# A change to a kernel

A Trainium2 kernel in raw Bass. Each change is traced through the code before it is run; then its result is given, and at the end why.

## The inputs

From the reference program:

~~~python
D_MODEL = 1024
BATCH = 1
SEQ = 256
DEPTH = 1
MEM_LEN = 256
D_MIX = D_MODEL
D_RWKV = D_MIX // 2
D_CONV = D_MIX - D_RWKV
RWKV_HEAD = 64
RWKV_HEADS = D_RWKV // RWKV_HEAD
CONV_WIDTH = 31
DECAY_LORA = 64
AAA_LORA = 64
MV_LORA = 32
GATE_LORA = 128
XA_HEADS = 4
XA_HEAD_DIM = D_MODEL // XA_HEADS
D_FF = -(-8 * D_MODEL // (3 * 256)) * 256
RMS_EPS = 1e-6
LN_EPS = 1e-5
GN_EPS = 64e-5
DECAY_SCALE = math.exp(-0.5)
N_RWKV_COLS = 3 * D_RWKV + DECAY_LORA + AAA_LORA + GATE_LORA
N_IN_FIRST = 2 * D_CONV + N_RWKV_COLS
N_IN_REST = N_IN_FIRST + MV_LORA
DEPTH_2 = 2
N_MIXERS = 2
N_A_LAYERS = (DEPTH_2 + N_MIXERS - 1) // N_MIXERS
N_B_LAYERS = DEPTH_2 // N_MIXERS
ATTN_HEAD_DIM = 128
ATTN_HEADS = D_MODEL // ATTN_HEAD_DIM
MOBA_BLOCK = 256
MOBA_TOPK = 3
Q_CHUNK = 128
ROPE_THETA = 10000.0
SSM_EXPAND = 2
SSM_D_INNER = SSM_EXPAND * D_MODEL
SSM_HEAD_DIM = 64
SSM_HEADS = SSM_D_INNER // SSM_HEAD_DIM
SSM_GROUPS = 8
SSM_HEADS_PER_GROUP = SSM_HEADS // SSM_GROUPS
def setup_inputs(seed=0):
    out = dict(first_inputs(seed))
    for name, value in second_inputs(seed + 1).items():
        if name != "x":
            out[name + "_2"] = value
    return out
def setup_inputs(seed=0):
    import zlib
    import numpy as np
    out = dict(_drawn_inputs(seed))
    spreads = {}
    factors = {'conv_ln_b': 3.551,
     'k_k': 7.281,
     'lnx_b': 4.956,
     'ffn1_norm_2': 3.38,
     'ffn2_norm_2': 3.835,
     'attn_q_norm_2': 8.0,
     'attn_k_norm_2': 8.0,
     'ssm_conv_b_2': 4.496,
     'ssm_norm_2': 8.103}
    for name, (base, spread) in spreads.items():
        noise = np.random.default_rng([zlib.crc32(name.encode()), seed]).standard_normal(out[name].shape)
        drawn = base * np.exp(spread * noise) if base else spread * noise
        out[name] = __import__('jax').numpy.asarray(drawn.astype(out[name].dtype))
    for name, factor in factors.items():
        out[name] = (out[name] * factor).astype(out[name].dtype)
    return out
~~~

## The kernel

This version passes the check below. Parts that the changes do not touch are left out, as marked.

~~~python
import math
from collections import namedtuple
from contextlib import ExitStack
import concourse.bass as bass
from concourse import mybir
F32 = mybir.dt.float32
F32R = mybir.dt.float32r
I32 = mybir.dt.int32
ALU = mybir.AluOpType
ACT = mybir.ActivationFunctionType
AX = mybir.AxisListType
P = 128
T = 256
TT = T // P
D = 1024
KC = D // P
FF = 2816
NB = FF // 256
HD = 64
CK = 64
NCK = T // CK
G = 8
R = 3
H = 4
LOOP = 12
# ... lines 26 to 32 stand in the diff
    FIRST[_name] = _n
    _n += _count
NSLOTS = _n
PCOLS = [("gain", 80), ("ssm_norm", 16), ("mu", 14), ("w0", 4), ("a0", 4), ("k_k", 4), ("k_a", 4), ("r_k", 4),
         ("lnx_g", 4), ("lnx_b", 4), ("conv_w", 124), ("conv_b", 4), ("ln_g", 4), ("ln_b", 4),
         ("sconv_w", 128), ("sconv_b", 32), ("wa_up", 512), ("g_up", 512), ("w_dt", 256)]
PROWS = [("q_gain", 128), ("k_gain", 128), ("dt_bias", 32), ("a_log", 32),
         ("d_skip", 32)]
CCOLS = [("ident", 128), ("pair", 128), ("ones", 128), ("upper", 128), ("future", 128),
         ("s_lt_t", 64), ("s_le_t", 64), ("eye64", 64), ("off1T", 64), ("off", 384), ("inv_freq", 64), ("zeros", 64)]
def offsets(table):
    at, out = 0, {}
    for name, width in table:
        out[name] = (at, width)
        at += width
    return out, at
PAT, NP_ = offsets(PCOLS)
RAT, NR_ = offsets(PROWS)
CAT, NC_ = offsets(CCOLS)
def build_program(nc, W, cols, rows, post_gains, consts, x_in, mem_in, pos_in, out):
    with ExitStack() as ctx:
# ... lines 54 to 60 left out
        h_hi = sb("h_hi", KC * T, F32R)[:].rearrange("p (c t) -> p c t", c=KC)
        h_lo = sb("h_lo", KC * T, F32R)[:].rearrange("p (c t) -> p c t", c=KC)
# ... lines 63 to 81 left out
        PS = ctx.enter_context(nc.psum_tensor("PS", [P, 8, 512], F32))
        def pc(name, i=0, n=1):
            at = PAT[name][0] + i
            return ptab[:, at:at + n]
        def row(name):
            at, w = RAT[name]
            return rtab[:, at:at + w]
        def cn(name, i=0, n=None):
            at, w = CAT[name]
            n = w if n is None else n
            return ctab[:, at + i:at + i + n]
        ident = cn("ident")
# ... lines 94 to 130 left out
        RU, U = v_f[:, 0:512], v_f[:, 512:1024]
# ... lines 132 to 153 left out
        xsT = xsT_r.rearrange("p (c t) -> p c t", c=16)
        y_s = xsT_r.rearrange("p (t d) -> p t d", t=TT)
        bcT = region(o, 4096).rearrange("p (c t) -> p c t", c=16); o += 4096
        xtok_r = region(o, 4096); o += 4096
        xtok = xtok_r.rearrange("p (t d) -> p t d", t=TT)
        z_r = region(o, 4096); o += 4096
        z_s = z_r.rearrange("p (t d) -> p t d", t=TT)
        Btok = region(o, 1024).rearrange("p (g n) -> p g n", g=G); o += 1024
# ... lines 162 to 168 left out
        junk = region(o, 256); o += 256
# ... lines 170 to 172 left out
        dta_r, dt_, dte, aexp = sm(64), sm(64), sm(64), sm(32)
        dta = dta_r.rearrange("p (t h) -> p t h", t=TT)
        nacs, dec0, eacs = sm(64), sm(32), sm(32)
        cvar, cstd, crstd, bst, bag = sm(2), sm(2), sm(2), sm(12), sm(4)
        ymean, ynvar, ynstd, ynrstd = sm(16), sm(16), sm(16), sm(16)
        ysms, ysstd, ysr = sm(16), sm(16), sm(16)
# ... lines 179 to 193 left out
        S = namedtuple("Signals", NAMES)(*[sem(n) for n in NAMES])
        loaded = [sem(f"loaded{r}") for r in range(R)]
        def done(eng, name, slot, i=0):
            eng.wait_ge(S.half_done, LOOP * i + 2 * (FIRST[name] + slot) + 2)
        def ffn_half(f, kind, b):
            at = {"G": 3 * b - 1 if b else 0, "U": 3 * b if b else 1, "D": 3 * b + 4 if b < NB - 1 else 32}[kind]
# ... lines 200 to 203 left out
        def _(pool):
# ... lines 205 to 247 left out
            pool.wait_ge(S.rows_loaded, 16)
            pool.wait_ge(S.sT_ready, 10)
# ... lines 250 to 252 left out
            def gate(n):
# ... lines 254 to 256 left out
                tt(y, y, z_s[:, t, g * 256:(g + 1) * 256], ALU.mult).then_inc(S.g_yev, 1)
# ... lines 258 to 295 left out
        def _(pe):
            mm = nc.tensor.matmul
            def norm(k, src=xn):
                pe.wait_ge(S.xn_ready, 4 * k + 2)
                for c in range(KC):
                    if c == 2:
                        pe.wait_ge(S.xn_ready, 4 * k + 4)
                    for t in range(TT):
                        at = c % 2 * 256 + t * P
# ... lines 305 to 311 left out
            def feat_half(n, bank, j, i=0, normed=None):
                pe.wait_ge(S.lo_ready, LOOP * i + n + 1)
                for c in range(KC):
                    if normed is not None and c % 2 == 0:
                        pe.wait_ge(S.hT_ready, 8 * normed + c + 2)
# ... lines 317 to 320 left out
            def feat_slot(n, bank, i=0, normed=None):
                feat_half(n, bank, 0, i, normed)
                feat_half(n + 1, bank, 1, i)
            def rows_half(n, hi, lo, bank, start, stop, i=0, last_of_x=False):
                pe.wait_ge(S.lo_ready, LOOP * i + n + 1)
                for t in range(TT):
                    ts = slice(t * P, (t + 1) * P)
# ... lines 328 to 334 left out
            def rows_matrix(name, bank, n=4, first=0, normed=None, last_of_x=False):
                for j in range(2 * n):
                    if normed is not None:
                        pe.wait_ge(S.hT_ready, 8 * normed + j + 1)
                    rows_half(2 * (FIRST[name] + first) + j, h_hi[:, j % KC, :], h_lo[:, j % KC, :], bank, j == 0,
                              j == 2 * n - 1, 0, last_of_x and j == 2 * n - 1)
# ... lines 341 to 362 left out
            def attention(a, src_q, src_k, src_v, dtiles, first, causal):
# ... lines 364 to 379 left out
                def transposed(h):
                    pe.wait_ge(S.prob_ready, 4 * a + h + 1)
                    for m in range(2):
                        for t in range(TT):
                            if causal and m > t:
                                continue
                            at = m * T + t * P
# ... lines 387 to 389 left out
                def output(h):
                    pe.wait_ge(S.probT_ready, 4 * a + h + 1)
                    for j in range(dtiles):
                        c = (first + h) * dtiles + j
                        o_ = h * dtiles + j
                        at = o_ % 2 * T
# ... lines 396 to 409 left out
            for n in range(11):
# ... lines 411 to 413 left out
                if n == 2:
                    pe.wait_ge(S.lora_ready, 3)
                    for q, rows_ in enumerate((slice(0, 64), slice(64, 128))):
                        for c in range(4):
                            at = PAT["wa_up"][0] + c * P
# ... lines 419 to 534 left out
            for c in range(4):
                for t in range(TT):
                    at = c % 2 * T + t * P
# ... lines 538 to 540 left out
            def mixed_rows(js):
                for j in js:
                    pe.wait_ge(S.yf_ready, [1, 1, 1, 1, 2, 2, 3, 3][j])
                    rows_half(2 * FIRST["w_out"] + j, h_hi[:, j, :], h_lo[:, j, :], 0, j == 0, j == 7, 0, j == 7)
            mixed_rows(range(4))
            pe.wait_ge(S.yn_ready, 2)
            for c in range(4):
                for t in range(TT):
                    at = c % 2 * T + t * P
                    last = nc.tensor.transpose(PS[:, 4 + c // 2, at:at + P], Y[:, t, c * P:(c + 1) * P], ident)
# ... lines 551 to 554 left out
            for n in range(4):
                if n == 0:
                    pe.wait_ge(S.hT_ready, 16)
                if n >= 2:
                    pe.wait_ge(S.kmT_ready, n - 1)
                feat_slot(2 * (FIRST["km"] + n), 4 + n % 2)
            pe.wait_ge(S.x_part, 4)
            rows_matrix("vm", 0)
# ... lines 563 to 565 left out
            for n in range(4):
                feat_slot(2 * (FIRST["wq"] + n), n, 0, None if n else 2)
# ... lines 568 to 570 left out
            rows_matrix("wo", 4, last_of_x=True)
# ... lines 572 to 576 left out
            rows_matrix("q", 0, normed=5)
            rows_matrix("k", 4)
            pe.wait_ge(S.qk_evac, 4)
            rows_matrix("v", 0)
            for q, src in enumerate((q_r, k_r)):
# ... lines 582 to 586 left out
                s3 = src.rearrange("p (t d) -> p t d", t=TT)
                for h in range(8):
                    for t in range(TT):
                        at = h % 2 * T + t * P
                        last = nc.tensor.transpose(PS[:, 4 + h // 2, at:at + P], s3[:, t, h * P:(h + 1) * P], ident)
                last.then_inc(S.qkT_done, 1)
            pe.wait_ge(S.qkT_ready, 8)
            pe.wait_ge(S.v_ready, 4)
            pe.wait_ge(S.rounded_ready, 1)
            attention(1, qT, kT2, v2, 1, 0, True)
            pe.wait_ge(S.o_ready, 6)
            attention(2, qT, kT2, v2, 1, 4, True)
            pe.wait_ge(S.o_ready, 8)
            rows_matrix("attn_o", 4, last_of_x=True)
            norm(6)
            ffn(2)
# ... lines 603 to 645 stand in the diff
                if n >= 2:
                    pe.wait_ge(S.g_lt, n - 1)
                    pe.wait_ge(S.g_w, n - 1)
                mm(PS[:, b, :], ident_r, future_r.unsqueeze(1).broadcast_to([P, 4, P]), start=True, stop=False)
                for r in range(4):
                    h = 4 * g + r
                    for part in (dta_hi, dta_lo):
                        mm(PS[:, b, r * P:(r + 1) * P], part[:, t, h:h + 1].broadcast_to([P, P]), upper_r,
                           start=False, stop=r == 3 and part is dta_lo)
                mm(PS[:, 2 + b, 0:P], bcT[:, g, t * P:(t + 1) * P], bcT[:, 8 + g, t * P:(t + 1) * P],
                   start=True, stop=True).then_inc(S.g_cb, 1)
            def back(n):
                g, t, b = n // 2, n % 2, n % 2
                if t == 0:
# ... lines 660 to 662 left out
                    mm(PS[:, 6, 0:256], Btok[:, g, :], xdec[:, g % 2, :], start=True, stop=True).then_inc(S.g_st, 1)
                else:
# ... lines 665 to 667 left out
                    mm(PS[:, 7, 0:256], bcT[:, 8 + g, P:T], stT[:, g % 2, :], start=True, stop=True)
# ... lines 669 to 672 left out
                for r in range(4):
                    last = mm(PS[:, 4 + b, r * 64:(r + 1) * 64], Wd[:, b, r, :], xdt[:, b, r * 64:(r + 1) * 64],
# ... lines 675 to 677 left out
            for n in range(2 * G):
                if n + 1 < 2 * G:
                    front(n + 1)
                back(n)
            def out_transposes(n):
                pe.wait_ge(S.ysn_ready, 2 * n + 2)
                for j in range(2):
                    for t in range(TT):
                        c = 2 * n + j
                        last = nc.tensor.transpose(PS[:, n % 4, j * T + t * P:j * T + (t + 1) * P],
                                                   y_s[:, t, c * P:(c + 1) * P], ident)
# ... lines 689 to 691 left out
            for n in range(8):
                pe.wait_ge(S.ysT_ready, 2 * n + 2)
                for j in range(2):
                    c = (2 * n + j) % KC
                    rows_half(2 * (FIRST["ssm_out"] + n) + j, h_hi[:, c, :], h_lo[:, c, :], 4, n == 0 and j == 0,
# ... lines 697 to 702 left out
        def _(act):
            A = nc.scalar.activation
            cursor = [0]
            def split(last, i=0):
                while cursor[0] <= min(last, 2 * NSLOTS - 1):
                    n = cursor[0]
                    if n % 2 == 0:
                        act.wait_ge(loaded[n // 2 % R], i * (16 * LOOP // 2 // R) + 16 * (n // 2 // R + 1))
                    if n >= H:
                        act.wait_ge(S.half_done, LOOP * i + n - H + 1)
                    A(w_hi[:, n % H, :], raw[:, n % (2 * R), :], ACT.Copy).then_inc(S.hi_ready, 1)
                    cursor[0] += 1
            def when_done(name, slot):
                split(2 * (FIRST[name] + slot) + 4)
                done(act, name, slot)
            def warm_sqrt():
                A(warm, warm, ACT.Sqrt)
            def stats(k, src=X, parts=0):
# ... lines 721 to 728 left out
                A(std, ms, ACT.Sqrt).then_inc(S.std_ready, 1)
# ... lines 730 to 737 left out
            def ysquare(k, bank, name, slot):
                for t in range(TT):
# ... lines 740 to 743 left out
                    for h in range(2):
                        A(xn[:, t, h * 512:(h + 1) * 512], PS[:, bank + 2 * t + h, :], ACT.Square,
                          accum_out=yssq[:, 2 * t + h:2 * t + h + 1]).then_inc(S.yssq_ready, 1)
                act.wait_ge(S.yms_ready, k + 1)
                A(ystd, yms, ACT.Sqrt).then_inc(S.ystd_ready, 1)
            def ffn(f):
                def silu(b, i=0, ii=0):
# ... lines 751 to 755 left out
                    A(sg[:, b % 2, :], PS[:, 4 + 2 * (b % 2), :], ACT.Silu).then_inc(S.silu_ready, 1)
# ... lines 757 to 770 left out
            def attention(a, scale, causal):
                def exps(h):
                    act.wait_ge(S.nmax_ready, 4 * a + h + 1)
                    for t in range(TT):
                        keys, s = (P if causal and t == 0 else T), 2 * h + t
                        last = A(prob[:, s, 0:keys], PS[:, h, t * T:t * T + keys], ACT.Exp, bias=nmax[:, s:s + 1],
                                 scale=scale, accum_out=psum_[:, s:s + 1])
# ... lines 778 to 790 left out
            act.dma_start(rtab[:], rows.broadcast_to([P, NR_])).then_inc(S.rows_loaded, 16)
# ... lines 792 to 801 left out
            for n in range(11):
# ... lines 803 to 808 left out
                elif n < 9:
                    A(glu[:, (n - 7) * 512:(n - 6) * 512], PS[:, n % 4, :], ACT.Copy).then_inc(S.pin_ready, 1)
# ... lines 811 to 816 left out
                if n == 2:
# ... lines 818 to 822 left out
                    for c in range(4):
                        A(decay[:, c * T:(c + 1) * T], PS[:, 4 + c // 2, c % 2 * T:(c % 2 + 1) * T], ACT.Sigmoid,
                          bias=pc("w0", c))
                    for c in range(4):
                        last = A(a_f[:, c * T:(c + 1) * T], PS[:, 6 + c // 2, c % 2 * T:(c % 2 + 1) * T], ACT.Sigmoid,
                                 bias=pc("a0", c))
                    last.then_inc(S.a_ready, 1)
                    act.wait_ge(S.a_ready, 1)
                    A(invP, decay, ACT.Exp, scale=DECAY).then_inc(S.decay_ready, 1)
                    act.wait_ge(S.decay_ready, 1)
                    A(decay, decay, ACT.Exp, scale=-DECAY).then_inc(S.decay_ready, 1)
                if n == 4:
                    act.wait_ge(S.g_done, 1)
                    A(g_f, PS[:, 6:8, :].rearrange("p a b -> p (a b)"), ACT.Copy).then_inc(S.g_ready, 1)
                if n == 5:
                    act.wait_ge(S.kkmax_ready, 1)
                    A(tmp, tmp, ACT.Sqrt).then_inc(S.kk_std, 1)
            split(25)
            act.wait_ge(S.tok_done, 1)
            for i, (bank, dst, t) in enumerate(((0, V_t, 0), (1, V_t, 1), (2, K_t, 0), (3, K_t, 1),
                                                (6, B_t, 0), (7, B_t, 1))):
                if i % 2 == 0:
                    A(dst[:, t, :], PS[:, bank, :], ACT.Copy).then_inc(S.tok_ready, 1)
            act.wait_ge(S.ang_ready, 1)
            A(trig, trig, ACT.Sin).then_inc(S.trig_ready, 1)
            for lv in range(5):
                for t in range(TT):
                    act.wait_ge(S.invq_done, 2 * lv + t + 1)
                    A(Qis[t], PS[:, 3 * t, :], ACT.Copy).then_inc(S.invq_ready, 1)
            for g in range(NCK):
                t, cp = g // 2, 64 * (g % 2)
                act.wait_ge(S.ru_done, g + 1)
                A(RU[cp:cp + 64, :], PS[cp:cp + 64, 0, :], ACT.Copy).then_inc(S.ru_ready, 1)
                act.wait_ge(S.u_done, g + 1)
                A(U[cp:cp + 64, :], PS[cp:cp + 64, 1, :], ACT.Copy).then_inc(S.u_ready, 1)
                act.wait_ge(S.yc_done, g + 1)
                A(Y[cp:cp + 64, t, :], PS[cp:cp + 64, 2, :], ACT.Copy).then_inc(S.yc_ready, 1)
            act.wait_ge(S.cvar_ready, 1)
            A(cstd, cvar, ACT.Sqrt).then_inc(S.cstd_ready, 1)
            act.wait_ge(S.cnT_done, 1)
            for c in range(4):
                A(YF[:, c, :], PS[:, 6 + c // 2, c % 2 * T:(c % 2 + 1) * T], ACT.Silu, bias=pc("ln_b", c),
                  scale=pc("ln_g", c)).then_inc(S.convY_ready, 1)
            act.wait_ge(S.convY_ready, 4)
            A(h_hi[:, 0:4, :], YF[:, 0:4, :], ACT.Copy).then_inc(S.yf_hi, 1)
            act.wait_ge(S.ynvar_ready, 1)
            A(ynstd, ynvar, ACT.Sqrt).then_inc(S.ynstd_ready, 1)
            split(2 * FIRST["w_out"] + 5)
            for n in range(2):
                cs = slice(4 + 2 * n, 6 + 2 * n)
                act.wait_ge(S.yT_ready, n + 1)
                A(h_hi[:, cs, :], YF[:, cs, :], ACT.Copy).then_inc(S.yf_hi, 1)
# ... lines 875 to 878 left out
            warm_sqrt()
            split(2 * (FIRST["w_out"] + 3) + 4)
            to_h(1)
            ysquare(0, 0, "w_out", 3)
            for n in range(4):
                when_done("km", n)
                A(kmT[:, 2 * n:2 * n + 2, :], PS[:, 4 + n % 2, :].rearrange("p (c t) -> p c t", c=2), ACT.Copy)\
# ... lines 886 to 888 left out
            when_done("vm", 3)
            for b in range(4):
                A(vm[:, b // 2, b % 2 * 512:(b % 2 + 1) * 512], PS[:, b, :], ACT.Copy).then_inc(S.vm_ready, 1)
            to_h(2)
            for n in range(4):
                when_done("wq", n)
                A(qT[:, 2 * n:2 * n + 2, :], PS[:, n, :].rearrange("p (c t) -> p c t", c=2), ACT.Copy)\
                    .then_inc(S.qT_ready, 1)
            attention(0, 1.0 / 16, False)
            def outputs(a, first, banks):
                for n in range(banks):
                    act.wait_ge(S.o_done, [0, 4, 6][a] + n + 1)
                    A(h_hi[:, first + 2 * n:first + 2 * n + 2, :], PS[:, n, :].rearrange("p (c t) -> p c t", c=2),
                      ACT.Copy).then_inc(S.o_hi, 1)
            outputs(0, 0, 4)
            warm_sqrt()
            split(2 * (FIRST["wo"] + 3) + 4)
# ... lines 906 to 912 left out
            for q, (dst, bank) in enumerate(((q_r, 0), (k_r, 4))):
                when_done("qk"[q], 3)
                for b in range(4):
                    A(dst[:, b * 512:(b + 1) * 512], PS[:, bank + b, :], ACT.Copy).then_inc(S.qk_evac, 1)
                act.wait_ge(S.qk_evac, 4 * (q + 1))
                A(rt1, dst, ACT.Square).then_inc(S.qk_sq, 1)
                act.wait_ge(S.qk_ms, q + 1)
                A(qkstd[:, q * 16:(q + 1) * 16], qkms[:, q * 16:(q + 1) * 16], ACT.Sqrt).then_inc(S.qk_std, 1)
            when_done("v", 3)
            for b in range(4):
                A(v2[:, b // 2, b % 2 * 512:(b % 2 + 1) * 512], PS[:, b, :], ACT.Copy).then_inc(S.v_ready, 1)
            split(2 * FIRST["attn_o"] + 3)
            for q, dst in enumerate((qT, kT2)):
                act.wait_ge(S.qkT_done, q + 1)
                for n in range(4):
                    A(dst[:, 2 * n:2 * n + 2, :], PS[:, 4 + n, :].rearrange("p (c t) -> p c t", c=2), ACT.Copy)\
                        .then_inc(S.qkT_ready, 1)
            for half in range(2):
                attention(1 + half, 128 ** -0.5, True)
                outputs(1 + half, 4 * half, 2)
            warm_sqrt()
            split(2 * FIRST["attn_o"] + 11)
            norm(6)
            ffn(2)
# ... lines 937 to 953 stand in the diff
                A(dst, ctmp[:, c // 2 % 4, c % 2 * T:(c % 2 + 1) * T], ACT.Silu).then_inc(S.xbc_ready, 1)
            for n in range(16):
                when_done("xbc", n)
                if n >= 4:
                    act.wait_ge(S.xbc_ready, 2 * n - 6)
                for j in range(2):
# ... lines 960 to 986 stand in the diff
                act.wait_ge(S.g_cb, n + 1)
                if n >= 2:
                    act.wait_ge(S.g_w, n - 1)
                for r in range(4):
                    h = 4 * g + r
                    last = A(LT[:, b, r, :], PS[:, b, r * P:(r + 1) * P], ACT.Exp,
                             bias=nacs[:, t * 32 + h:t * 32 + h + 1])
                last.then_inc(S.g_lt, 1)
                if t == 0:
                    act.wait_ge(S.g_st, g + 1)
                    if g >= 2:
                        act.wait_ge(S.g_y, n - 2)
# ... lines 999 to 1010 stand in the diff
                    split(2 * FIRST["ssm_out"] + c - KC + 4)
                    act.wait_ge(S.half_done, 2 * FIRST["ssm_out"] + c - KC + 1)
                A(h_hi[:, c % KC, :], PS[:, c // 2 % 4, c % 2 * T:(c % 2 + 1) * T], ACT.Copy,
                  scale=pc("ssm_norm", c)).then_inc(S.ysT_hi, 1)
            warm_sqrt()
            split(2 * FIRST["ssm_out"] + 18)
            norm(9)
            ffn(4)
        @block.vector
        def _(dve):
            v = nc.vector
            steps = [0]
            def step(ins):
                steps[0] += 1
                ins.then_inc(S.dve_step, 1)
                dve.wait_ge(S.dve_step, steps[0])
            cursor = [0]
            def split(last, i=0):
                while cursor[0] <= min(last, 2 * NSLOTS - 1):
                    n = cursor[0]
                    dve.wait_ge(S.hi_ready, LOOP * i + n + 1)
                    v.tensor_tensor(w_lo[:, n % H, :], raw[:, n % (2 * R), :], w_hi[:, n % H, :].bitcast(F32),
                                    ALU.subtract).then_inc(S.lo_ready, 1)
                    cursor[0] += 1
            def when_done(name, slot):
                split(2 * (FIRST[name] + slot) + 4)
                done(dve, name, slot)
            def stats(k, src=X, dst=xn):
                dve.wait_ge(S.ssq_ready, 4 * (k + 1))
                step(v.tensor_tensor(ms, ssq[:, 0:4:2], ssq[:, 1:4:2], ALU.add))
                v.tensor_scalar(ms, ms, 1.0 / D, 1e-6, ALU.mult, ALU.add).then_inc(S.ms_ready, 1)
                dve.wait_ge(S.std_ready, k + 1)
                step(v.reciprocal(rstd, std))
                for hs in (slice(0, 256), slice(256, 1024)):
                    for t in range(TT):
                        v.tensor_scalar(dst[:, t, hs], src[:, t, hs], rstd[:, t:t + 1], None, ALU.mult)\
                            .then_inc(S.xn_ready, 1)
            def to_h(k):
                for c in range(KC):
                    dve.wait_ge(S.hT_hi, 8 * k + c // 2 * 2 + 2)
                    v.scalar_tensor_tensor(h_lo[:, c, :], PS[:, 4 + c // 2, c % 2 * T:(c % 2 + 1) * T],
                                           pc("gain", 8 * k + c), h_hi[:, c, :].bitcast(F32), ALU.mult, ALU.subtract)\
                        .then_inc(S.hT_ready, 1)
            def norm(k, after=None):
                stats(k)
                if after:
                    split(2 * (FIRST[after[0]] + after[1]) + 4)
                to_h(k)
            def ynorm(k, bank):
                dve.wait_ge(S.yssq_ready, 4 * (k + 1))
                step(v.tensor_tensor(yms, yssq[:, 0:4:2], yssq[:, 1:4:2], ALU.add))
                v.tensor_scalar(yms, yms, 1.0 / D, 1e-6, ALU.mult, ALU.add).then_inc(S.yms_ready, 1)
                dve.wait_ge(S.ystd_ready, k + 1)
                step(v.reciprocal(yrstd, ystd))
                dve.wait_ge(S.gain_loaded, 16 * (k + 1))
                parts = [(t, slice(h * 512, (h + 1) * 512), bank + 2 * t + h) for t in range(TT) for h in range(2)]
# ... lines 1067 to 1070 left out
                for n, (t, hs, b) in enumerate(parts):
# ... lines 1072 to 1075 left out
                    v.tensor_tensor(X[:, t, hs], X[:, t, hs], xn[:, t, hs], ALU.add).then_inc(S.x_part, 1)
                    dve.wait_ge(S.x_part, 4 * k + n + 1)
            residuals = [0]
            def residual(bank, factor, name, slot):
# ... lines 1080 to 1084 left out
                for t in range(TT):
                    if t:
                        done(dve, name, slot)
                    for h in range(2):
                        hs = slice(h * 512, (h + 1) * 512)
                        v.scalar_tensor_tensor(X[:, t, hs], PS[:, bank + 2 * t + h, :], factor, X[:, t, hs],
                                               ALU.mult, ALU.add).then_inc(S.x_part, 1)
# ... lines 1092 to 1154 left out
            v.tensor_copy(upper_r, cn("upper")).then_inc(S.rounded_ready, 1)
# ... lines 1156 to 1196 left out
            v.scalar_tensor_tensor(invP, newton, 2.0, invP, ALU.add, ALU.mult).then_inc(S.invP_ready, 1)
# ... lines 1198 to 1215 left out
            for i, (bank, dst, t) in enumerate(((0, V_t, 0), (1, V_t, 1), (2, K_t, 0), (3, K_t, 1),
                                                (6, B_t, 0), (7, B_t, 1))):
                if i % 2 == 1:
                    v.tensor_copy(dst[:, t, :], PS[:, bank, :]).then_inc(S.tok_ready, 1)
# ... lines 1220 to 1257 left out
            for t in range(TT):
# ... lines 1259 to 1267 left out
                v.tensor_tensor(heads(RBT), grams(6, 0), m24(cn("s_le_t")), ALU.mult).then_inc(S.gram_ready, 1)
# ... lines 1269 to 1272 left out
                v.tensor_tensor(h8(Loff), h8(NL), b8(cn("off", 64, 64)), ALU.mult).then_inc(S.inv_ready, 1)
# ... lines 1274 to 1297 left out
            def head_stats(t):
                ts, sq = slice(8 * t, 8 * t + 8), sqr[:, t * 512:(t + 1) * 512].rearrange("p (h d) -> p h d", h=8)
# ... lines 1300 to 1313 left out
            v.tensor_scalar(cvar, bag[:, 1:4:2], 1e-5, None, ALU.add).then_inc(S.cvar_ready, 1)
# ... lines 1315 to 1325 left out
            v.tensor_scalar(ynvar, ynvar, 1.0 / 64, 64e-5, ALU.mult, ALU.add).then_inc(S.ynvar_ready, 1)
# ... lines 1327 to 1352 left out
            when_done("wq", 3)
            def outputs(a, first, banks):
                for n in range(banks):
                    dve.wait_ge(S.o_hi, [0, 4, 6][a] + n + 1)
                    cs = slice(first + 2 * n, first + 2 * n + 2)
                    v.tensor_tensor(h_lo[:, cs, :], PS[:, n, :].rearrange("p (c t) -> p c t", c=2),
                                    h_hi[:, cs, :].bitcast(F32), ALU.subtract).then_inc(S.o_ready, 1)
            attention(0, 1.0 / 16, False)
            outputs(0, 0, 4)
            when_done("wo", 3)
# ... lines 1363 to 1365 left out
            when_done("ffn0", 32)
# ... lines 1367 to 1370 left out
            dve.wait_ge(S.rows_loaded, 16)
            norm(5, ("ffn1", 32))
            hd = lambda ap: ap.rearrange("p (s d) -> p s d", s=16)
            for q in range(2):
                when_done("qk"[q], 3)
                dve.wait_ge(S.qk_sq, q + 1)
                qs = slice(q * 16, (q + 1) * 16)
                step(v.tensor_reduce(qkms[:, qs], hd(rt1), AX.X, ALU.add))
                v.tensor_scalar(qkms[:, qs], qkms[:, qs], 1.0 / 128, 1e-6, ALU.mult, ALU.add).then_inc(S.qk_ms, 1)
            for q, (src, gain) in enumerate(((q_r, "q_gain"), (k_r, "k_gain"))):
                split(2 * FIRST["v"] + 3 + q)
                dve.wait_ge(S.qk_std, q + 1)
                qs = slice(q * 16, (q + 1) * 16)
                step(v.reciprocal(qkr[:, qs], qkstd[:, qs]))
                step(v.tensor_tensor(hd(src), hd(src), qkr[:, qs].unsqueeze(2).broadcast_to([P, 16, 128]), ALU.mult))
                v.tensor_tensor(hd(src), hd(src), row(gain).unsqueeze(1).broadcast_to([P, 16, 128]), ALU.mult)\
                    .then_inc(S.qk_normed, 1)
                dve.wait_ge(S.qk_normed, q + 1)
                s4 = src.rearrange("p (t h d) -> p t h d", t=TT, h=8)
                w1 = rt1.rearrange("p (t h d) -> p t h d", t=TT, h=8)
                for t in range(TT):
                    cos = tr[:, 1, t, :].unsqueeze(1).broadcast_to([P, 8, 64])
                    split(cursor[0] if cursor[0] < 2 * FIRST["attn_o"] + 4 else 0)
# ... lines 1394 to 1398 left out
                v.tensor_tensor(hs_(src, 0), hs_(rt1, 0), hs_(rt2, 0), ALU.subtract)
                v.tensor_tensor(hs_(src, 64), hs_(rt1, 64), hs_(rt2, 64), ALU.add).then_inc(S.qk_roped, 1)
            split(2 * FIRST["attn_o"] + 3)
            attention(1, 128 ** -0.5, True)
            outputs(1, 0, 2)
            attention(2, 128 ** -0.5, True)
            outputs(2, 4, 2)
            residual(4, 1.0, "attn_o", 3)
            norm(6, ("attn_o", 3))
            ffn(2)
            residual(0, 0.5, "ffn2", 32)
            norm(7, ("ffn2", 32))
# ... lines 1411 to 1433 stand in the diff
                ps = PS[:, 4 + c // 2 % 4, c % 2 * T:(c % 2 + 1) * T]
                dst = ctmp[:, c // 2 % 4, c % 2 * T:(c % 2 + 1) * T]
                for back in (1, 2):
                    step(v.scalar_tensor_tensor(dst[:, back:T], ps[:, 0:T - back], pc("sconv_w", (3 - back) * 32 + c),
                                                dst[:, back:T], ALU.mult, ALU.add))
                v.scalar_tensor_tensor(dst[:, 3:T], ps[:, 0:T - 3], pc("sconv_w", c), dst[:, 3:T], ALU.mult,
                                       ALU.add).then_inc(S.conv4_ready, 1)
            dve.wait_ge(S.dta_ready, 1)
# ... lines 1442 to 1447 stand in the diff
            b4 = lambda ap: ap.unsqueeze(2).broadcast_to([P, 4, 64])
            def finish(n):
                g, t, b = n // 2, n % 2, n % 2
                gs = slice(g * 256, (g + 1) * 256)
                y = y_s[:, t, gs]
                dve.wait_ge(S.g_y, n + 1)
                dve.wait_ge(S.g_dx, n + 1)
                last = v.tensor_tensor(y, dx[:, b, :], PS[:, 4 + b, 0:256], ALU.add)
                if t:
                    step(last)
# ... lines 1458 to 1463 stand in the diff
                    dve.wait_ge(S.g_y, n - 1)
                dve.wait_ge(S.g_lt, n + 1)
                v.tensor_tensor(Wd[:, b, :, :], LT[:, b, :, :], PS[:, 2 + b, 0:P].unsqueeze(1).broadcast_to([P, 4, P]),
# ... lines 1467 to 1483 stand in the diff
                v.scalar_tensor_tensor(h_lo[:, c % KC, :], PS[:, c // 2 % 4, c % 2 * T:(c % 2 + 1) * T],
                                       pc("ssm_norm", c), h_hi[:, c % KC, :].bitcast(F32), ALU.mult, ALU.subtract)\
                    .then_inc(S.ysT_ready, 1)
            residual(4, 1.0, "ssm_out", 7)
            norm(9, ("ssm_out", 7))
            ffn(4)
            residual(0, 0.5, "ffn4", 32)
def constants():
    import numpy as np
    c = np.zeros((P, NC_), np.float32)
    def put(name, value):
        at, width = CAT[name]
        c[:, at:at + width] = np.asarray(value, np.float32).reshape(P, width)
    i, j = np.arange(P)[:, None], np.arange(P)[None, :]
    s, t = i % CK, np.arange(CK)[None, :]
    put("ident", i == j)
    put("pair", i // HD == j // HD)
    put("ones", np.ones((P, P)))
    put("upper", i <= j)
    put("future", np.where(j < i, -1e30, 0.0))
# ... lines 1504 to 1509 left out
    put("off", np.stack([off(s, t, 2 ** lv) for lv in range(6)], 1))
    put("inv_freq", np.broadcast_to(np.float32(10000.0) ** (-np.arange(64, dtype=np.float32) / np.float32(64)), (P, 64)))
    return c
def kernel(**inputs):
    import numpy as np
    import concourse.bacc as bacc
    from concourse.bass_utils import run_bass_kernel_spmd
    a = {name: np.asarray(value) for name, value in inputs.items()}
    def feat(w):
        n = w.shape[1] // 256
        return w.reshape(KC, P, n, 2, P).transpose(2, 1, 3, 0, 4).reshape(n, P, 2048)
    def rows(w):
        n = w.shape[0] // 256
        return w.reshape(n, 2, P, 1024).transpose(0, 2, 1, 3).reshape(n, P, 2048)
    def ffn(gate, up, down):
        g, u, d = feat(gate), feat(up), rows(down)
        order = [g[0], u[0]]
        for b in range(1, NB):
            order += [g[b], u[b], d[b - 1]]
        return np.stack(order + [d[NB - 1]])
    wi = a["w_in_first"]
    w_in = np.concatenate([wi[:, D + 1536:], wi[:, D + 512:D + 1024], wi[:, D:D + 512], wi[:, D + 1024:D + 1536],
                           wi[:, :D]], 1)
    wkv, gu, qkv, win2 = a["wkv"][0], a["w_gu"][0], a["attn_w_qkv_2"][0], a["ssm_w_in_2"][0]
    def ffn2(which, i):
        return ffn(a[f"ffn{which}_w_gate_2"][i], a[f"ffn{which}_w_up_2"][i], a[f"ffn{which}_w_down_2"][i])
    parts = {"w_in": feat(w_in), "km": feat(wkv[:, :D]), "vm": rows(wkv[:, D:]), "w_out": rows(a["w_out"][0]),
# ... lines 1537 to 1544 stand in the diff
        return w.reshape(-1, P).T
    g = a["norm_gains"][0]
    f1, mx, f2 = a["ffn1_norm_2"], a["mix_norm_2"], a["ffn2_norm_2"]
    gains = [g[0], a["mem_norm_g"], g[2], g[4], f1[0], mx[0], f2[0], f1[1], mx[1], f2[1]]
    wa = np.concatenate([a["w_up"][0], a["a_up"][0]], 0)
    wdt = win2[:, 6144:].reshape(KC, P, 32).transpose(1, 0, 2).reshape(P, 256)
    values = {"gain": col(np.concatenate(gains)), "ssm_norm": col(a["ssm_norm_2"][0]), "mu": col(a["mu_first"]),
              "w0": col(a["w0"][0]), "a0": col(a["a0"][0]), "k_k": col(a["k_k"][0]), "k_a": col(a["k_a"][0]),
              "r_k": col(a["r_k"][0].reshape(-1)), "lnx_g": col(a["lnx_g"][0]), "lnx_b": col(a["lnx_b"][0]),
              "conv_w": col(a["conv_w"][0].reshape(-1)), "conv_b": col(a["conv_b"][0]), "ln_g": col(a["conv_ln_g"][0]),
              "ln_b": col(a["conv_ln_b"][0]), "sconv_w": col(a["ssm_conv_w_2"][0].reshape(-1)),
              "sconv_b": col(a["ssm_conv_b_2"][0]), "wa_up": wa, "g_up": a["g_up"][0], "w_dt": wdt}
    cols = np.ascontiguousarray(np.concatenate([values[n] for n, _ in PCOLS], 1))
    rvals = {"q_gain": a["attn_q_norm_2"][0], "k_gain": a["attn_k_norm_2"][0],
             "dt_bias": a["ssm_dt_bias_2"][0], "a_log": a["ssm_a_log_2"][0], "d_skip": a["ssm_d_2"][0]}
    rws = np.concatenate([rvals[n] for n, _ in PROWS])[None, :]
    arrays = {"W": W, "cols": cols, "rows": rws, "post_gains": np.ascontiguousarray(g[1::2]), "consts": constants(),
              "x": np.ascontiguousarray(a["x"][0]),
              "mem": np.ascontiguousarray(a["mem"][0]),
              "pos": np.ascontiguousarray(a["positions_2"][0].reshape(TT, P).T.astype(np.int32))}
# ... lines 1565 to 1570 left out
~~~

## The check

Each version is built for the chip and then run in the instruction-level simulator with its race detector on. The run must end, and the outputs must be finite and agree with the reference within bounds. A version can fail by a data race, a semaphore race, a deadlock, NaN or inf, wrong values, a read of memory that it has not written, or a refusal by the build. The simulator fills memory that was never written with NaN and refuses most reads of bytes that still belong to an earlier tile.

## Change 1, to the kernel above

~~~diff
--- before.py
+++ after.py
@@ -26,7 +26,7 @@
 DECAY = math.exp(-0.5)
 STREAM = [("w_in", 11), ("w_out", 4), ("km", 4), ("vm", 4), ("wq", 4), ("wo", 4), ("ffn0", 33), ("ffn1", 33),
           ("q", 4), ("k", 4), ("v", 4), ("attn_o", 4), ("ffn2", 33), ("ffn3", 33),
-          ("z", 8), ("xbc", 16), ("ssm_out", 8), ("ffn4", 33)]
+          ("xbc", 16), ("z", 8), ("ssm_out", 8), ("ffn4", 33)]
 FIRST = {}
 _n = 0
 for _name, _count in STREAM:
@@ -603,43 +603,46 @@
             norm(7)
             ffn(3)
             norm(8)
-            pe.wait_ge(S.hT_ready, 72)
-            for t in range(TT):
-                for c in range(KC):
-                    ts = slice(t * P, (t + 1) * P)
-                    mm(PS[:, 4 + t, 0:32], h_hi[:, c, ts].bitcast(F32), pc("w_dt", c * 32, 32), start=c == 0, stop=False)
-                    last = mm(PS[:, 4 + t, 0:32], h_lo[:, c, ts].bitcast(F32), pc("w_dt", c * 32, 32), start=False,
-                              stop=c == KC - 1)
-            last.then_inc(S.dt_done, 1)
-            for half in range(2):
-                if half:
-                    pe.wait_ge(S.z_ready2, 4)
-                rows_matrix("z", 0, first=4 * half)
-            pe.wait_ge(S.dta_ready, 1)
-            for t in range(TT):
-                mm(PS[:, 6, t * 32:(t + 1) * 32], cn("upper"), dta[:, t, :], start=True, stop=True)
-            mm(PS[:, 6, 64:96], cn("ones"), dta[:, 0, :], start=True, stop=True).then_inc(S.acs_done, 1)
-            pe.wait_ge(S.acs_ready, 1)
             for n in range(16):
                 bank = [4, 5, 6, 7][n % 4]
                 if n >= 4:
                     pe.wait_ge(S.conv4_ready, 2 * (n - 3))
-                feat_slot(2 * (FIRST["xbc"] + n), bank)
+                feat_slot(2 * (FIRST["xbc"] + n), bank, 0, None if n else 8)
+                if n == 0:
+                    for t in range(TT):
+                        for c in range(KC):
+                            ts = slice(t * P, (t + 1) * P)
+                            mm(PS[:, t, 0:32], h_hi[:, c, ts].bitcast(F32), pc("w_dt", c * 32, 32), start=c == 0,
+                               stop=False)
+                            last = mm(PS[:, t, 0:32], h_lo[:, c, ts].bitcast(F32), pc("w_dt", c * 32, 32), start=False,
+                                      stop=c == KC - 1)
+                    last.then_inc(S.dt_done, 1)
+                if n == 5:
+                    pe.wait_ge(S.dta_ready, 1)
+                    for t in range(TT):
+                        mm(PS[:, 2, t * 32:(t + 1) * 32], cn("upper"), dta[:, t, :], start=True, stop=True)
+                    mm(PS[:, 2, 64:96], cn("ones"), dta[:, 0, :], start=True, stop=True).then_inc(S.acs_done, 1)
+            def to_tokens(ns):
+                for n in ns:
+                    if n < 4:
+                        pe.wait_ge(S.xbc_ready, 32)
+                    else:
+                        pe.wait_ge(S.sT_ready, n - 3)
+                    for q in range(4):
+                        if n < 8:
+                            src = xsT[:, n % 4 * 4 + q, n // 4 * P:(n // 4 + 1) * P]
+                        else:
+                            src = bcT[:, (n - 8) * 4 + q, 0:P]
+                        last = nc.tensor.transpose(PS[:, 4 + n % 4, q * P:(q + 1) * P], src, ident)
+                    last.then_inc(S.sT_done, 1)
+            pe.wait_ge(S.acs_ready, 1)
+            rows_matrix("z", 0)
+            to_tokens(range(4))
+            pe.wait_ge(S.z_ready2, 4)
+            rows_matrix("z", 0, first=4)
+            to_tokens(range(4, 10))
             pe.wait_ge(S.z_ready2, 8)
-            for n in range(10):
-                if n < 4:
-                    pe.wait_ge(S.xbc_ready, 32)
-                else:
-                    pe.wait_ge(S.sT_ready, n - 3)
-                for q in range(4):
-                    if n < 8:
-                        src = xsT[:, n % 4 * 4 + q, n // 4 * P:(n // 4 + 1) * P]
-                    else:
-                        src = bcT[:, (n - 8) * 4 + q, 0:P]
-                    last = nc.tensor.transpose(PS[:, n % 4, q * P:(q + 1) * P], src, ident)
-                last.then_inc(S.sT_done, 1)
             pe.wait_ge(S.sT_ready, 10)
-            pe.wait_ge(S.conv4_ready, 32)
             pe.wait_ge(S.dsplit_hi, 2)
             def front(n):
                 g, t, b = n // 2, n % 2, n % 2
@@ -937,17 +940,6 @@
             norm(7)
             ffn(3)
             norm(8)
-            act.wait_ge(S.dt_abs, 1)
-            A(dte, dte, ACT.Exp, scale=-1.0).then_inc(S.dt_exp, 1)
-            act.wait_ge(S.rows_loaded, 16)
-            A(aexp, row("a_log"), ACT.Exp).then_inc(S.aneg, 1)
-            act.wait_ge(S.dt_exp, 1)
-            A(dte, dte, ACT.Ln, bias=1.0).then_inc(S.dt_ln, 1)
-            for half in range(2):
-                when_done("z", 4 * half + 3)
-                for b in range(4):
-                    at = half * 1024 + b % 2 * 512
-                    A(z_s[:, b // 2, at:at + 512], PS[:, b, :], ACT.Silu).then_inc(S.z_ready2, 1)
             def conv_silu(c):
                 act.wait_ge(S.conv4_ready, c + 1)
                 dst = (xsT if c < 16 else bcT)[:, c % 16, :]
@@ -960,27 +952,44 @@
                     c = 2 * n + j
                     A(ctmp[:, n % 4, j * T:(j + 1) * T], PS[:, 4 + n % 4, j * T:(j + 1) * T], ACT.Identity,
                       bias=pc("sconv_b", c), scale=pc("sconv_w", 3 * 32 + c)).then_inc(S.conv1_ready, 1)
+                if n == 1:
+                    act.wait_ge(S.dt_abs, 1)
+                    A(dte, dte, ACT.Exp, scale=-1.0).then_inc(S.dt_exp, 1)
+                    act.wait_ge(S.rows_loaded, 16)
+                    A(aexp, row("a_log"), ACT.Exp).then_inc(S.aneg, 1)
+                    act.wait_ge(S.dt_exp, 1)
+                    A(dte, dte, ACT.Ln, bias=1.0).then_inc(S.dt_ln, 1)
                 if n:
                     conv_silu(2 * n - 2)
                     conv_silu(2 * n - 1)
             conv_silu(30)
             conv_silu(31)
+            def z_gate(half):
+                when_done("z", 4 * half + 3)
+                for b in range(4):
+                    at = half * 1024 + b % 2 * 512
+                    A(z_s[:, b // 2, at:at + 512], PS[:, b, :], ACT.Silu).then_inc(S.z_ready2, 1)
+            def tokens_in(ns):
+                for n in ns:
+                    act.wait_ge(S.sT_done, n + 1)
+                    if n < 8:
+                        dst = xtok[:, n // 4, n % 4 * 512:(n % 4 + 1) * 512]
+                    else:
+                        dst = Btok[:, (n - 8) * 4:(n - 7) * 4, :].rearrange("p g n -> p (g n)")
+                    A(dst, PS[:, 4 + n % 4, :], ACT.Copy).then_inc(S.sT_ready, 1)
+            z_gate(0)
+            tokens_in(range(4))
+            z_gate(1)
+            tokens_in(range(4, 10))
             act.wait_ge(S.acs_ready, 1)
             A(dec0, dec0, ACT.Exp).then_inc(S.decay2_done, 1)
             A(eacs, nacs[:, 32:64], ACT.Exp, scale=-1.0).then_inc(S.decay2_done, 1)
-            for n in range(10):
-                act.wait_ge(S.sT_done, n + 1)
-                if n < 8:
-                    dst = xtok[:, n // 4, n % 4 * 512:(n % 4 + 1) * 512]
-                else:
-                    dst = Btok[:, (n - 8) * 4:(n - 7) * 4, :].rearrange("p g n -> p (g n)")
-                A(dst, PS[:, n % 4, :], ACT.Copy).then_inc(S.sT_ready, 1)
             def gated_square(n):
                 g, t = n // 2, n % 2
                 act.wait_ge(S.g_yev, n + 1)
                 if n >= 1:
                     act.wait_ge(S.ys_sq, n)
-                A(junk, y_s[:, t, g * 256:(g + 1) * 256], ACT.Square, accum_out=ysms[:, t * G + g:t * G + g + 1])\
+                A(junk, y_s[:, t, g * 256:(g + 1) * 256], ACT.Square, accum_out=ysms[:, n:n + 1])\
                     .then_inc(S.ys_sq, 1)
             for n in range(2 * G):
                 g, t, b = n // 2, n % 2, n % 2
@@ -999,12 +1008,14 @@
                     A(stT[:, g % 2, :], PS[:, 6, 0:256], ACT.Copy).then_inc(S.g_stready, 1)
                 if n >= 3:
                     gated_square(n - 3)
-            warm_sqrt()
+                if n == G + 3:
+                    act.wait_ge(S.ys_ms, 1)
+                    A(ysstd[:, 0:G], ysms[:, 0:G], ACT.Sqrt).then_inc(S.ys_std, 1)
+            split(2 * FIRST["ssm_out"] + 3)
             for n in range(2 * G - 3, 2 * G):
                 gated_square(n)
-            act.wait_ge(S.ys_ms, 1)
-            A(ysstd, ysms, ACT.Sqrt).then_inc(S.ys_std, 1)
-            split(2 * FIRST["ssm_out"] + 3)
+            act.wait_ge(S.ys_ms, 2)
+            A(ysstd[:, G:2 * G], ysms[:, G:2 * G], ACT.Sqrt).then_inc(S.ys_std, 1)
             for c in range(16):
                 act.wait_ge(S.ysT_done, c // 2 + 1)
                 if c >= KC:
@@ -1411,23 +1422,26 @@
             ffn(3)
             residual(0, 0.5, "ffn3", 32)
             norm(8, ("ffn3", 32))
-            dve.wait_ge(S.dt_done, 1)
-            for t in range(TT):
-                last = v.tensor_tensor(dt_[:, t * 32:(t + 1) * 32], PS[:, 4 + t, 0:32], row("dt_bias"), ALU.add)
-            step(last)
-            step(v.tensor_scalar(dte, dt_, -1.0, None, ALU.mult))
-            v.tensor_tensor(dte, dte, dt_, ALU.max).then_inc(S.dt_abs, 1)
-            dve.wait_ge(S.dt_ln, 1)
-            step(v.scalar_tensor_tensor(dt_, dt_, 0.0, dte, ALU.max, ALU.add))
-            dve.wait_ge(S.aneg, 1)
-            for t in range(TT):
-                last = v.scalar_tensor_tensor(dta[:, t, :], dt_[:, t * 32:(t + 1) * 32], -1.0, aexp, ALU.mult, ALU.mult)
-            last.then_inc(S.dta_ready, 1)
-            when_done("z", 7)
-            dve.wait_ge(S.acs_done, 1)
-            step(v.tensor_scalar(nacs, PS[:, 6, 0:64], -1.0, None, ALU.mult))
-            v.tensor_tensor(dec0, nacs[:, 0:32], PS[:, 6, 64:96], ALU.add).then_inc(S.acs_ready, 1)
             for c in range(32):
+                if c == 2:
+                    dve.wait_ge(S.dt_done, 1)
+                    for t in range(TT):
+                        last = v.tensor_tensor(dt_[:, t * 32:(t + 1) * 32], PS[:, t, 0:32], row("dt_bias"), ALU.add)
+                    step(last)
+                    step(v.tensor_scalar(dte, dt_, -1.0, None, ALU.mult))
+                    v.tensor_tensor(dte, dte, dt_, ALU.max).then_inc(S.dt_abs, 1)
+                if c == 6:
+                    dve.wait_ge(S.dt_ln, 1)
+                    step(v.scalar_tensor_tensor(dt_, dt_, 0.0, dte, ALU.max, ALU.add))
+                    dve.wait_ge(S.aneg, 1)
+                    for t in range(TT):
+                        last = v.scalar_tensor_tensor(dta[:, t, :], dt_[:, t * 32:(t + 1) * 32], -1.0, aexp, ALU.mult,
+                                                      ALU.mult)
+                    last.then_inc(S.dta_ready, 1)
+                if c == 14:
+                    dve.wait_ge(S.acs_done, 1)
+                    step(v.tensor_scalar(nacs, PS[:, 2, 0:64], -1.0, None, ALU.mult))
+                    v.tensor_tensor(dec0, nacs[:, 0:32], PS[:, 2, 64:96], ALU.add).then_inc(S.acs_ready, 1)
                 if c % 2 == 0:
                     when_done("xbc", c // 2)
                 dve.wait_ge(S.conv1_ready, c // 2 * 2 + 2)
@@ -1442,6 +1456,7 @@
             v.tensor_copy(dta_hi, dta).then_inc(S.dsplit_hi, 1)
             dve.wait_ge(S.dsplit_hi, 1)
             v.tensor_tensor(dta_lo, dta, dta_hi.bitcast(F32), ALU.subtract).then_inc(S.dsplit_hi, 1)
+            split(2 * (FIRST["z"] + 8) - 1)
             dve.wait_ge(S.sT_ready, 10)
             dve.wait_ge(S.decay2_done, 2)
             r4 = lambda ap: ap.rearrange("p (r d) -> p r d", r=4)
@@ -1458,6 +1473,16 @@
                     step(v.tensor_tensor(r4(dx[:, b, :]), r4(PS[:, 7, 0:256]), b4(eacs[:, 4 * g:4 * g + 4]), ALU.mult))
                     last = v.tensor_tensor(y, y, dx[:, b, :], ALU.add)
                 last.then_inc(S.g_sum, 1)
+            def group_means(half):
+                dve.wait_ge(S.ys_sq, G * (half + 1))
+                ms_ = ysms[:, G * half:G * (half + 1)]
+                v.tensor_scalar(ms_, ms_, 1.0 / 256, 1e-6, ALU.mult, ALU.add).then_inc(S.ys_ms, 1)
+            def group_scales(half):
+                dve.wait_ge(S.ys_std, half + 1)
+                step(v.reciprocal(ysr[:, G * half:G * (half + 1)], ysstd[:, G * half:G * (half + 1)]))
+                for n in range(G * half, G * (half + 1)):
+                    y = y_s[:, n % 2, n // 2 * 256:(n // 2 + 1) * 256]
+                    v.tensor_scalar(y, y, ysr[:, n:n + 1], None, ALU.mult).then_inc(S.ysn_ready, 1)
             for n in range(2 * G):
                 b = n % 2
                 if n >= 2:
@@ -1467,17 +1492,16 @@
                                 ALU.mult).then_inc(S.g_w, 1)
                 if n >= 1:
                     finish(n - 1)
+                if n == G + 3:
+                    group_means(0)
+                if n == G + 4:
+                    group_scales(0)
             finish(2 * G - 1)
-            dve.wait_ge(S.ys_sq, 2 * G)
-            v.tensor_scalar(ysms, ysms, 1.0 / 256, 1e-6, ALU.mult, ALU.add).then_inc(S.ys_ms, 1)
-            dve.wait_ge(S.ys_std, 1)
-            step(v.reciprocal(ysr, ysstd))
-            for g in range(G):
-                for t in range(TT):
-                    y = y_s[:, t, g * 256:(g + 1) * 256]
-                    v.tensor_scalar(y, y, ysr[:, t * G + g:t * G + g + 1], None, ALU.mult).then_inc(S.ysn_ready, 1)
             split(2 * FIRST["ssm_out"] + 3)
             for c in range(16):
+                if c == KC:
+                    group_means(1)
+                    group_scales(1)
                 if c >= KC:
                     split(2 * FIRST["ssm_out"] + c - KC + 4)
                 dve.wait_ge(S.ysT_hi, c // 2 * 2 + 2)
@@ -1537,8 +1561,8 @@
              "wq": feat(a["wq"][0]), "wo": rows(a["wo"][0]), "ffn0": ffn(gu[:, :FF], gu[:, FF:], a["w_down"][0]),
              "ffn1": ffn2(1, 0), "q": rows(qkv[:, :D]), "k": rows(qkv[:, D:2 * D]), "v": rows(qkv[:, 2 * D:]),
              "attn_o": rows(a["attn_w_o_2"][0]), "ffn2": ffn2(2, 0), "ffn3": ffn2(1, 1),
-             "z": np.concatenate([rows(win2[:, :1024]), rows(win2[:, 1024:2048])]),
-             "xbc": feat(win2[:, 2048:6144]), "ssm_out": rows(a["ssm_w_out_2"][0]), "ffn4": ffn2(2, 1)}
+             "xbc": feat(win2[:, 2048:6144]),
+             "z": np.concatenate([rows(win2[:, :1024]), rows(win2[:, 1024:2048])]), "ssm_out": rows(a["ssm_w_out_2"][0]), "ffn4": ffn2(2, 1)}
     W = np.concatenate([parts[name] for name, _ in STREAM])
     assert W.shape == (NSLOTS, P, 2048)
     def col(w):
~~~

### Trace

1. Hunks in order.
- STREAM: "xbc" (16 slots) now precedes "z" (8 slots).
- PE: the dt product moves to banks 0 and 1 after xbc slot 0. The acs product moves to bank 2 after slot 5. z uses banks 0 to 3 after the conv, and token transposes use banks 4 to 7. Semaphores: dt_done, acs_done, acs_ready, sT_done, sT_ready, z_ready2.
- ACT: the dt exponentials move to n == 1. `z_gate` and `tokens_in` alternate. `gated_square` writes column n of ysms. The square root is cut into two halves on ys_ms and ys_std, the first at n == G + 3.
- DVE: dt work at c == 2, 6 and 14. A split for z is added. `group_means` and `group_scales` are called at n == 11, at n == 12 and at c == KC.
- Host: the "z" and "xbc" entries swap places in `parts`.

2. Do the weights still match the slots? `W = np.concatenate([parts[name] for name, _ in STREAM])` follows STREAM by name, and FIRST is built from the same list. They match.

3. Is bank 4 free for xbc slot 0? With normed=8, chunk 0 waits for hT_ready 66, which covers chunks 0 and 1 of norm 8, the two held in bank 4. Chunk 6 waits for 72. Slot 1, in bank 5, follows on a PE that has already waited for 72. Banks 0 and 1 for dt were last read by the ffn3 residual, before norm 8's statistics. DVE reads dt at c == 2. The next writer, z, waits for acs_ready, which DVE issues at c == 14. Ordered.

4. Can the dt chain lock? Write F for FIRST["xbc"].
- DVE does c = 0 and 1 after splitting to half 2F+4, then waits for dt_done. PE gives that after halves 2F and 2F+1.
- ACT at n = 1 gives its two conv1 increments before waiting for dt_abs, which DVE gives at c == 2 before needing conv1_ready 4.
- At c == 6, dt_ln and aneg come from ACT's n == 1.
- PE at n == 5 needs half 2F+11. DVE splits to 2F+12 at c == 8, after dta_ready at c == 6.
- At c == 14, acs_done needs only slot 5, and DVE had split to 2F+16 at c == 12.
No cycle here.

5. Does the weight pipeline advance through z? Let Z = F + 16. After c = 30 both engines have split to 2Z+2. DVE then runs `split(2 * (FIRST["z"] + 8) - 1)`, up to 2Z+15. ACT's `z_gate(0)` goes to 2Z+10, and its last half needs half_done 2Z+7, which PE reaches in the first z matrix. `z_gate(1)` goes to 2Z+18 and needs half_done 2Z+15. PE can reach it because halves up to 2Z+14 have hi data from ACT and lo data from DVE. `done` for slot 7 needs 2Z+16, which index 2Z+15 supplies. It moves.

6. Token transposes. n = 0 to 3 wait for xbc_ready 32, so every conv read of banks 4 to 7 is over. n = 4 waits for sT_ready 1, n = 9 for 6. Each bank is evacuated before reuse. `front` writes banks 0 to 3 only after z_ready2 8, and `back` uses banks 4 to 7 after sT_ready 10.

7. Can Pool multiply by z_s before the second `z_gate` has landed? Its own start waits for sT_ready 10, and the body of `gate` is partly left out. PE waits for z_ready2 8 before `front(0)`, and DVE's g_sum follows g_y from PE. Any wait by `gate` on g_sum would carry the order, but that wait stands in the left-out lines.

8. First half of the norm. gated_square(7) runs at ACT n = 10 and raises ys_sq to 8. It needs g_yev 8, hence finish(7), which DVE does at n = 8. At n = 11 ACT issues LT(11) and g_lt 12, then gated_square(8), then waits for ys_ms 1. DVE at n = 11 waits for g_lt 12, does finish(10), then `group_means(0)` with ys_sq 8. ys_ms becomes 1 and ACT issues the root. DVE at n = 12 waits for g_lt 13, which ACT gives once past that point, then `group_scales(0)` with ys_std 1. Columns 0 to 7 are groups 0 to 3 with both t, and y is `y_s[:, n % 2, n // 2 * 256...]`, matching `gated_square`. ysn_ready reaches 8, so out_transposes 0 to 3, which wait for 2, 4, 6 and 8, may run.

9. Second half: who raises ys_ms to 2, and what must precede it? On ACT, after the loop:
`for n in range(2 * G - 3, 2 * G): gated_square(n)` raises ys_sq to 16, then
`act.wait_ge(S.ys_ms, 2)`, then the root, and only then `for c in range(16)`, which holds the `.then_inc(S.ysT_hi, 1)`.
On DVE, after finish(15):
`for c in range(16): if c == KC: group_means(1) ...`, and each trip has `dve.wait_ge(S.ysT_hi, c // 2 * 2 + 2)`.
- At c = 0 the `if c == KC` is false. DVE waits for ysT_hi 2.
- ysT_hi is 0, because ACT has not entered its c loop. ACT waits for ys_ms 2.
- ys_ms is 1, from `group_means(0)`. The second increment is in `group_means(1)`, reached only at c = 8, after DVE has passed c = 0 to 7 and so needed ysT_hi 8.

10. Could another increment break the cycle? ys_ms is incremented only inside `group_means`, called at n == 11 and at c == 8. In the printed code ysT_hi is incremented only in ACT's c loop. It belongs to this final stage, where the passing code had the same single producer. The PE transposes raise ysT_done, not either of these. The old code raised ys_ms before DVE's c loop, so the reordering made the cycle. It does not depend on timing, since each engine's stream is in program order.

11. Does the split before the loops matter? Both engines run `split(2 * FIRST["ssm_out"] + 3)`. ACT's is before gated_square(13). It needs half_done of at most 2·FIRST["ssm_out"], which the z product has met. Both engines therefore reach the waits of step 9.

12. Weighing. Steps 3 to 6 close on printed waits, and step 8 on printed waits and the left-out wait of `gate` on g_sum. Step 7 leans on an unseen wait and is at most a possible race. The wait cycle of step 9 is certain on every schedule: ACT stands at ys_ms 2 and DVE at ysT_hi 2, and each needs the other. The forecast is a hang near the end of the SSM layer.

Verdict before the run: it deadlocks (chance of passing: 2 in 100).

### Result

The version deadlocked.

~~~text
DeadlockException: Deadlock detected!
simulate(): machine quiescent with 26 timeline(s) still parked — deadlock:
  core 0 I-10196: parked on SemWait { wait: SyncWait { sync_type: semaphore, id: 237, ant_name: Some("ys_ms"), wait_mode: sem_ge_imm, wait_value: Some(2), wait_reg: None }, receive_overhead_ns: 8 }
  core 0 I-12559: parked on SemWait { wait: SyncWait { sync_type: semaphore, id: 110, ant_name: Some("ysT_hi"), wait_mode: sem_ge_imm, wait_value: Some(2), wait_reg: None }, receive_overhead_ns: 7 }
[cut]
~~~

## Trying a fix

Step 9 of the trace found this cycle: I-10196 is ACT's wait for ys_ms 2, and I-12559 is DVE's wait for ysT_hi 2. ACT must defer its second root to c == KC, before that trip's ysT_done wait, as DVE's second half already is.

~~~diff
--- before.py
+++ after.py
@@ -1015,7 +1015,8 @@
             for n in range(2 * G - 3, 2 * G):
                 gated_square(n)
-            act.wait_ge(S.ys_ms, 2)
-            A(ysstd[:, G:2 * G], ysms[:, G:2 * G], ACT.Sqrt).then_inc(S.ys_std, 1)
             for c in range(16):
+                if c == KC:
+                    act.wait_ge(S.ys_ms, 2)
+                    A(ysstd[:, G:2 * G], ysms[:, G:2 * G], ACT.Sqrt).then_inc(S.ys_std, 1)
                 act.wait_ge(S.ysT_done, c // 2 + 1)
                 if c >= KC:
~~~

Trips 0 to 7 need only the first-half scales, so ACT raises ysT_hi to 8 and DVE reaches group_means(1). The second root then precedes the wait for ysT_done 5, which needs ysn_ready 10. No count or memory use changes. The left-out PE transpose calls, the Pool gate and region overlaps could hide a race or another wait cycle, but the printed order makes passing likely. Chance of passing: 86 in 100.

The patched version passed the check.

The run confirms that moving ACT's second root to `c == KC`, ahead of that trip's `ysT_done` wait, is enough; it was not run on a chip. The patch cures the fault and keeps the split into halves, giving up nothing of the change. The forecast named the left-out PE transpose calls, the Pool gate and region overlaps as open risks; the check found no fault there.

## Why change 1 failed

The deciding rule comes from the code: a wait blocks everything behind it in the same engine's stream. Before the change, DVE raised `ys_ms` ahead of its `for c in range(16)`, so neither engine's wait for the root depended on that loop.

A chip would hang too: the cycle is in the program order of two engines' waits, and the Trainium skill's page "Debugging Trainium Hangs" lists unsatisfiable semaphore waits as a cause. Not run there.

The trace in hindsight. The forecast was right. Step 9 decided it, and step 10 checked for another producer; both hold. So do the recounts: half_done 2Z+7 and 2Z+15 for the two z gates, and `xbc` splits to 2F+12 at c = 8. Step 7, and step 12 after it, wrongly say that the order of Pool behind the second `z_gate` leans on an unseen wait. ACT issues `z_gate(1)` before `tokens_in(range(4, 10))`, which gives the last six increments of `sT_ready`, so Pool's printed wait for `sT_ready` 10 already carries that order. The patched version keeps this code. It likewise supports steps 4, 5 and 8, whose waits it shares.

To carry over. When a stage is cut into halves and one engine's second half moves inside a loop, check that its partner's wait for that half comes after every increment that the first engine needs in order to reach it, and that what the first engine waits for next does not stand behind a wait that only its second half can release.
